# A change to a kernel

A Trainium2 kernel in Tile. Each change is traced through the code before it is run; then its result is given, and at the end why.

## The inputs

From the reference program:

~~~python
D_MODEL = 1024
BATCH = 1
SEQ = 128
DEPTH = 1
DEC_BATCH = 1
DEC_SEQ = 1024
PAST_LEN = 128
GRID_W = 64
NH_M = 4
DH_M = D_MODEL // NH_M
D_MLSTM = NH_M * DH_M
CHUNK = 64
N_Q = 8
N_KV = 2
G_Q = N_Q // N_KV
DH_A = 128
D_ATT_Q = N_Q * DH_A
D_ATT_KV = N_KV * DH_A
N_FREQ = DH_A // 4
ROPE_BASE = 10000.0
D_FF = 4 * D_MODEL
Q_BLOCK = 128
EPS = 1e-6
ALPHA = (2 * DEPTH) ** 0.25
BETA = (8 * DEPTH) ** -0.25
SPLITS = (D_MLSTM, D_MLSTM, D_MLSTM, D_MLSTM, 4 * NH_M, D_ATT_Q, D_ATT_KV, D_ATT_KV, D_MODEL, D_MODEL)
D_IN = sum(SPLITS)
kernel_name = 'hybrid_mlstm_gqa_dit_step'
_first_inputs = setup_inputs
_narrow_inputs = setup_inputs
~~~

The reference program's inputs, by name, type and shape:

~~~text
x_prompt: float32 [1, 128, 1024]
x_sample: float32 [1, 1024, 1024]
cache_k: float32 [1, 1, 128, 2, 128]
cache_v: float32 [1, 1, 128, 2, 128]
state_C: float32 [1, 1, 2, 4, 256, 256]
state_n: float32 [1, 1, 2, 4, 256]
state_m: float32 [1, 1, 2, 4]
c: float32 [1, 1024]
c_ctx: float32 [1024]
w_mod: float32 [1, 1024, 6144]
b_mod: float32 [1, 6144]
w_in: float32 [1, 1024, 7696]
b_gates: float32 [1, 16]
mlstm_norm_g: float32 [1, 1024]
q_norm_g: float32 [1, 128]
k_norm_g: float32 [1, 128]
w_bm: float32 [1, 1024, 1024]
w_ba: float32 [1, 1024, 1024]
w_out: float32 [1, 1024, 1024]
ln1_g: float32 [1, 1024]
ln1_b: float32 [1, 1024]
w_up: float32 [1, 1024, 4096]
w_down: float32 [1, 4096, 1024]
ln2_g: float32 [1, 1024]
ln2_b: float32 [1, 1024]
~~~

## The kernel

This version passes the check below. Parts that the changes do not touch are left out, as marked.

~~~python
from contextlib import ExitStack
import numpy as np
import concourse.bass as bass
import concourse.tile as tile
from concourse import mybir
from concourse._compat import with_exitstack
F32 = mybir.dt.float32
F32R = mybir.dt.float32r
AF = mybir.ActivationFunctionType
ALU = mybir.AluOpType
AX = mybir.AxisListType
D = 1024
KT = 8
NT = 9
NS = 8
TB = 384
NTB = 3
NH = 4
DH = 256
DFF = 4096
EPS = 1e-6
ALPHA = 2.0 ** 0.25
NEG = -1e30
RESERVE = 24.0
PRIME = 8
QM, KM, VM, OM, GT, QA, KA, VA, GM, GA = 0, 1024, 2048, 3072, 4096, 4112, 5136, 5392, 5648, 6672
@with_exitstack
def hybrid_step_kernel(
    ctx: ExitStack,
    tc: tile.TileContext,
    x_prompt, x_sample, cache_k, cache_v, state_C, state_n, state_m, c, c_ctx,
    w_mod, b_mod, w_in, b_gates, mlstm_norm_g, q_norm_g, k_norm_g, w_bm, w_ba, w_out,
    ln1_g, ln1_b, w_up, w_down, ln2_g, ln2_b,
    k_ident, k_sel, k_mask, k_cos, k_sin,
    y_prompt, y_sample, o_ck, o_cv, o_C, o_n, o_m,
):
    nc = tc.nc
    PSUM = bass.MemoryType.PSUM
    w_mod, w_in, w_bm, w_ba, w_out, w_up, w_down = (
        a[0] for a in (w_mod, w_in, w_bm, w_ba, w_out, w_up, w_down)
    )
    def pool(stack, name, bufs=1, **kw):
        return stack.enter_context(tc.tile_pool(name=name, bufs=bufs, reuse_waits="tile", **kw))
    def f(ap):
        return ap.bitcast(F32)
    cst = pool(ctx, "cst")
    tp = pool(ctx, "tp", 6)
    wp = pool(ctx, "wp", 4)
    rp = pool(ctx, "rp", 2)
    dr = pool(ctx, "dr", 1, space=bass.MemoryType.DRAM)
    def load(out, in_):
        nc.sync.dma_start(out=out, in_=in_)
    def store(out, in_):
        nc.sync.dma_start(out=out, in_=in_)
    def split(hi, lo, src):
        nc.scalar.activation(out=hi, in_=src, func=AF.Copy)
        nc.vector.tensor_tensor(out=lo, in0=src, in1=f(hi), op=ALU.subtract)
    def mm3(out, terms, start=True, stop=True):
        n = len(terms)
        for i, ((ah, al), (bh, bl)) in enumerate(terms):
            nc.tensor.matmul(out, lhsT=ah, rhs=bh, start=start and i == 0, stop=False)
            nc.tensor.matmul(out, lhsT=ah, rhs=bl, start=False, stop=False)
            nc.tensor.matmul(out, lhsT=al, rhs=bh, start=False, stop=stop and i == n - 1)
    def mm3g(out, terms, step, cost):
        n = len(terms)
        for i in range(0, n, step):
            mm3(out, terms[i:i + step], i == 0, i + step >= n)
            yield cost * step * 3
    def wslot(views, shape, wpool=None, tag="w"):
        raw = rp.tile([128, 1024], F32, tag="raw", name="raw")
        rv = raw[:].rearrange("p (k n) -> p k n", n=shape)
        for c0, ap in views:
            load(rv[:, :, c0:c0 + ap.shape[2]], ap)
        wpool = wpool or wp
        hi = wpool.tile([128, 1024], F32R, tag=tag + "h", name="wh")
        lo = wpool.tile([128, 1024], F32R, tag=tag + "l", name="wl")
        split(hi[:], lo[:], raw[:])
        return hi[:].rearrange("p (k n) -> p k n", n=shape), lo[:].rearrange("p (k n) -> p k n", n=shape)
    def kview(w):
        return w.rearrange("(k p) n -> p k n", p=128)
    def w_token(w, cols):
        v = kview(w)
        slots = []
        for q in range(4):
            views, c0 = [], 0
            for a, n in cols:
                views.append((c0, v[:, 2 * q:2 * q + 2, a:a + n]))
                c0 += n
            slots.append(wslot(views, 512))
        return [(slots[k // 2][0][:, k % 2, :], slots[k // 2][1][:, k % 2, :]) for k in range(KT)]
    def w_pair(w, a):
        v = kview(w)
        slots = [wslot([(0, v[:, 4 * q:4 * q + 4, a:a + 256])], 256) for q in range(2)]
        return [[(slots[k // 4][0][:, k % 4, 128 * m:128 * m + 128],
                  slots[k // 4][1][:, k % 4, 128 * m:128 * m + 128]) for k in range(KT)] for m in range(2)]
    def t_alloc():
        hi = tp.tile([128, KT, TB], F32R, tag="t", name="th")
        lo = tp.tile([128, KT, TB], F32R, tag="t", name="tl")
        return hi, lo
    def t_cols(t, k, s):
        o = (s % 3) * 128
        return t[0][:, k, o:o + 128], t[1][:, k, o:o + 128]
    ident = cst.tile([128, 128], F32, name="ident")
    sel = cst.tile([128, 2], F32, name="sel")
    mask = cst.tile([128, 2, 128], F32, name="mask")
    modT = cst.tile([128, 48, 2], F32, name="modT")
    sc1p = cst.tile([128, 8, 2], F32, name="sc1p")
    sc2p = cst.tile([128, 8, 2], F32, name="sc2p")
    bmT = cst.tile([128, 48], F32, name="bmT")
    silu = cst.tile([128, KT, 32], F32, name="silu")
    mg = cst.tile([128, 8], F32, name="mg")
    gq = cst.tile([128, 128], F32, name="gq")
    gk = cst.tile([128, 128], F32, name="gk")
    tmA = cst.tile([128, NT, 4, 4], F32, name="tmA")
    tmW = cst.tile([128, NT, 2, 4], F32, name="tmW")
    dec = cst.tile([128, 2, 4, NT], F32, name="dec")
    mhalf = cst.tile([128, 4], F32, name="mhalf")
    nc.gpsimd.memset(mhalf[:], -0.5)
    load(ident[:], k_ident)
    load(sel[:], k_sel)
    gmod = dr.tile([2, 2, 1024], F32, name="gmod")
    def mod_finish(n, ps, mmt, psx, tagx, brow, half=None):
        w = 512 if half is None else 256
        a = 512 * n + (half or 0) * 256
        if ps is not None:
            nc.vector.tensor_copy(out=mmt, in_=ps[:])
        if n // 2 in (2, 5):
            row = psx.tile([128, 512], F32, tag=tagx, name="modrow")
            nc.tensor.matmul(row[0:2, 0:w], lhsT=sel[:], rhs=mmt, start=True, stop=True)
            nc.vector.tensor_tensor(out=brow, in0=row[0:2, 0:w], in1=brow, op=ALU.add)
            store(gmod[n // 6, :, a % 1024:a % 1024 + w], brow)
        else:
            nb = w // 128
            b0 = a // 128
            mt = psx.tile([128, 4, 2], F32, tag=tagx, name="modt")
            for j in range(nb):
                nc.tensor.matmul(mt[:, j, :], lhsT=mmt[:, j * 128:j * 128 + 128], rhs=sel[:], start=True, stop=True)
            nc.vector.tensor_tensor(
                out=modT[:, b0:b0 + nb, :], in0=mt[:, 0:nb, :],
                in1=bmT[:, b0:b0 + nb].unsqueeze(2).to_broadcast([128, nb, 2]), op=ALU.add)
    wm = w_mod.rearrange("(p k) n -> p k n", k=KT)
    def xrow(s):
        return x_sample[0, 128 * s:128 * s + 128, :] if s < NS else x_prompt[0]
    st1 = ctx.enter_context(ExitStack())
    stg_ = ctx.enter_context(ExitStack())
    stf = ctx.enter_context(ExitStack())
    psg = pool(stg_, "psg", 2, space=PSUM, side="right")
    fmp = pool(stf, "fmp", 3, side="right")
    ps1 = pool(st1, "ps1", 1, space=PSUM)
    sts = st1.enter_context(ExitStack())
    stgs = [pool(sts, "stg", 2)]
    def gtile(shape=(128, 512)):
        return psg.tile(list(shape), F32, tag="g", name="g")
    def ttile(shape):
        return ps1.tile(list(shape), F32, tag="t", bufs=1, name="pt")
    def modulate(dst, s, srct, scp, sh0, tt):
        g = 0 if s < NS else 1
        for b in range(2):
            pt = tt([128, 4, 128])
            for j in range(4):
                k = 4 * b + j
                nc.tensor.transpose(pt[:, j, :], srct[:, k * 128:k * 128 + 128], ident[:])
            for j in range(4):
                k = 4 * b + j
                if j % 2:
                    nc.scalar.activation(out=dst[:, k, :], in_=pt[:, j, :], func=AF.Identity,
                                         bias=modT[:, sh0 + k, g:g + 1], scale=scp[:, k, g:g + 1])
                else:
                    nc.vector.tensor_scalar(dst[:, k, :], pt[:, j, :], scp[:, k, g:g + 1],
                                            modT[:, sh0 + k, g:g + 1], ALU.mult, ALU.add)
    rot = [0]
    def ctile(shape):
        tag, bufs = (("kv", 2), ("t", 1), ("kv", 2), ("s", 1))[rot[0] % 4]
        rot[0] += 1
        return ps1.tile(list(shape), F32, tag=tag, bufs=bufs, name="pc")
    hT = [t_alloc() for _ in range(NTB)]
    gw = ctx.enter_context(ExitStack())
    gwp = pool(gw, "gwp", 1)
    wgr = gwp.tile([128, KT, 16], F32, name="wgr")
    wgh = gwp.tile([128, KT, 4, 32], F32R, name="wgh")
    wgl = gwp.tile([128, KT, 4, 32], F32R, name="wgl")
    wz = gwp.tile([128, KT, 4, 32], F32, name="wz")
    IG = gwp.tile([36, 1152], F32, name="IG")
    FF = gwp.tile([36, 1152], F32, name="FF")
    bg = gwp.tile([128, 1], F32, name="bg")
    m0 = gwp.tile([36, 1], F32, name="m0")
    nc.gpsimd.memset(m0[:], 0.0)
    for j, src in enumerate((0, 8, 4, 12)):
        load(bg[32 * j:32 * j + 4, :], b_gates[0, src:src + 4].rearrange("(p o) -> p o", o=1))
    for d in range(2):
        load(m0[32 * d:32 * d + 4, :], state_m[0, 0, d].rearrange("(p o) -> p o", o=1))
    nc.gpsimd.memset(IG[:], 0.0)
    nc.gpsimd.memset(FF[:], 0.0)
    with ExitStack() as s0:
        p0 = pool(s0, "p0", 1)
        cT = p0.tile([128, KT, 2], F32, name="cT")
        load(cT[:, :, 0:1], c.rearrange("b (p k) -> p k b", k=KT))
        load(cT[:, :, 1:2], c_ctx.rearrange("(p k o) -> p k o", k=KT, o=1))
        sg = p0.tile([128, KT, 2], F32, name="sg")
        nc.gpsimd.memset(silu[:], 0.0)
        nc.scalar.activation(out=sg[:], in_=cT[:], func=AF.Sigmoid)
        nc.vector.tensor_tensor(out=silu[:, :, 0:2], in0=cT[:], in1=sg[:], op=ALU.mult)
        bml = p0.tile([48, 128], F32, name="bml")
        load(bml[:], b_mod[0].rearrange("(j p) -> j p", p=128))
        pb = ttile([128, 48])
        nc.tensor.transpose(pb[:], bml[:], ident[0:48, 0:48])
        nc.vector.tensor_copy(out=bmT[:], in_=pb[:])
        for n in (0, 2, 1, 3):
            ps = ctile([128, 512])
            for q in range(2):
                ch = p0.tile([128, 4, 512], F32, tag="ch", bufs=4, name="ch")
                load(ch[:], wm[:, 4 * q:4 * q + 4, 512 * n:512 * n + 512])
                for k in range(4):
                    nc.tensor.matmul(ps[32 * k:32 * k + 32, :], lhsT=silu[:, 4 * q + k, :], rhs=ch[:, k, :],
                                     start=q == 0, stop=q == 1)
            mmt = p0.tile([128, 512], F32, tag="mmt", bufs=2, name="mmt")[:]
            mod_finish(n, ps, mmt, ps1, "t", None)
        load(wgr[:], kview(w_in)[:, :, GT:GT + 16])
        nc.gpsimd.memset(wz[:], 0.0)
        for j, src in enumerate((0, 8, 4, 12)):
            nc.gpsimd.tensor_copy(out=wz[:, :, j, 0:4], in_=wgr[:, :, src:src + 4])
        split(wgh[:], wgl[:], wz[:])
        nc.vector.tensor_scalar(sc1p[:], modT[:, 8:16, :], 1.0, None, ALU.add)
        for s in range(NT):
            xt = p0.tile([128, D], F32, tag="xt", bufs=2, name="xt")
            load(xt[:], xrow(s))
            hf = p0.tile([128, KT, 128], F32, tag="hf", bufs=2, name="hf")
            modulate(hf, s, xt, sc1p, 0, ctile)
            o = (s % 3) * 128
            split(hT[s // 3][0][:, :, o:o + 128], hT[s // 3][1][:, :, o:o + 128], hf[:])
    load(mask[:], k_mask)
    load(mg[:], mlstm_norm_g[0].rearrange("(k p) -> p k", p=128))
    load(gq[:], q_norm_g.partition_broadcast(128).rearrange("p o d -> p (o d)"))
    load(gk[:], k_norm_g.partition_broadcast(128).rearrange("p o d -> p (o d)"))
    nc.gpsimd.tensor_scalar(gq[:], gq[:], float(128.0 ** -0.5), None, ALU.mult)
    kvd = [[dr.tile([128, 514], F32, name=f"kvd{h}_{s}") for s in range(NT)] for h in range(NH)]
    qd = [[dr.tile([128, 2, TB], F32, name=f"qd{h}_{b}") for b in range(NTB)] for h in range(NH)]
    hmd = [[dr.tile([128, 2, 128], F32, name=f"hmd{h}_{s}") for s in range(NT)] for h in range(NH)]
    ud = dr.tile([2, 2, 4, 1152], F32, name="ud")
    dd = dr.tile([2, 4, NT], F32, name="dd")
    qTd = [[dr.tile([128, 4, 128], F32, name=f"qTd{j}_{s}") for s in range(NT)] for j in range(2)]
    kTd = [dr.tile([128, 2, 128], F32, name=f"kTd{s}") for s in range(NT)]
    vd = [dr.tile([128, 256], F32, name=f"vd{s}") for s in range(NT)]
    gad = {nm: [[dr.tile([128, 2, TB], F32, name=f"{nm}{p}_{b}") for b in range(NTB)] for p in range(4)]
           for nm in ("om", "gm", "ga")}
    pad = [[dr.tile([128, 2, TB], F32, name=f"pa{p}_{b}") for b in range(NTB)] for p in range(4)]
    x1d = [dr.tile([128, D], F32, name=f"x1d{s}") for s in range(NT)]
    bsd = [[dr.tile([128, 2, 258], F32, name=f"bs{h}_{s}") for s in range(NS)] for h in range(NH)]
    C512, C384 = 0.2135, 0.16
    def proj_kv(h):
        w = w_token(w_in, [(KM + 256 * h, 256), (VM + 256 * h, 256)])
        yield 0
        for s in range(NT):
            g = gtile()
            yield from mm3g(g[:], [(t_cols(hT[s // 3], k, s), w[k]) for k in range(KT)], 2, C512)
            kv = stgs[-1].tile([128, 514], F32, tag="kv", name="kvs")
            nc.scalar.activation(out=kv[:, 0:512], in_=g[:], func=AF.Copy)
            nc.gpsimd.memset(kv[:, 512:513], 1.0)
            nc.gpsimd.memset(kv[:, 513:514], 0.0)
            store(kvd[h][s][:], kv[:])
    def proj_pair(a, dst):
        w = w_pair(w_in, a)
        yield 0
        for b in range(NTB):
            for m in range(2):
                g = gtile()
                yield from mm3g(g[:, 0:TB], [(w[m][k], (hT[b][0][:, k, :], hT[b][1][:, k, :])) for k in range(KT)], 2, C384)
                st = fmp.tile([128, TB], F32, tag="fm", name="fm")
                nc.scalar.activation(out=st[:], in_=g[:, 0:TB], func=AF.Copy)
                store(dst[b][:, m, :], st[:])
    def mod_late(n, half):
        a = 512 * n + 256 * half
        ps = gtile((128, 256))
        for q in range(2):
            raw = rp.tile([128, 1024], F32, tag="raw", name="raw")
            rv = raw[:].rearrange("p (k n) -> p k n", n=256)
            load(rv, wm[:, 4 * q:4 * q + 4, a:a + 256])
            for k in range(4):
                nc.tensor.matmul(ps[32 * k:32 * k + 32, :], lhsT=silu[:, 4 * q + k, :], rhs=rv[:, k, :], start=q == 0, stop=q == 1)
            yield 0.5
        brow = None
        if n // 2 in (2, 5):
            brow = stgs[-1].tile([128, 514], F32, tag="kv", name="brow")[0:2, 0:256]
            load(brow, b_mod[0, a:a + 256].partition_broadcast(2))
        mmt = stgs[-1].tile([128, 514], F32, tag="kv", name="mmt")[:, 0:256]
        nc.vector.tensor_copy(out=mmt, in_=ps[:])
        yield 0
        yield 0
        mod_finish(n, None, mmt, ps1, "t", brow, half)
    def run(gen):
        for _ in gen:
            pass
    with ExitStack() as sg_:
        gp = pool(sg_, "gp", 1)
        T1 = gp.tile([36, 1152], F32, name="T1")
        BB = gp.tile([36, 1152], F32, name="BB")
        MM = gp.tile([36, 1152], F32, name="MM")
        MI = gp.tile([36, NT], F32, name="MI")
        K1 = gp.tile([128, 1152], F32, name="K1")
        K2 = gp.tile([64, 1152], F32, name="K2")
        UW = gp.tile([36, 2, 1152], F32, name="UW")
        nc.gpsimd.memset(K2[:], 1.0)
        nc.gpsimd.memset(K2[:].rearrange("p (c t) -> p c t", t=128)[:, :, 0:1], 0.0)
        nc.gpsimd.memset(K1[:], 0.0)
        for b in range(NTB):
            g = gtile()
            mm3(g[:, 0:TB], [((wgh[:, k, :, :].rearrange("p g r -> p (g r)"), wgl[:, k, :, :].rearrange("p g r -> p (g r)")),
                              (hT[b][0][:, k, :], hT[b][1][:, k, :])) for k in range(KT)])
            for j, dst in enumerate((IG, FF)):
                r = 64 * j
                nc.vector.tensor_scalar(dst[0:4, b * TB:b * TB + TB], g[r:r + 4, 0:TB], bg[r:r + 4, :], None, ALU.add)
                r += 32
                if b < 2:
                    nc.vector.tensor_scalar(dst[32:36, 1024 - (b + 1) * TB:1024 - b * TB], g[r:r + 4, 0:TB][:, ::-1],
                                            bg[r:r + 4, :], None, ALU.add)
                else:
                    nc.vector.tensor_scalar(dst[32:36, 0:256], g[r:r + 4, 0:256][:, ::-1], bg[r:r + 4, :], None, ALU.add)
                    nc.vector.tensor_scalar(dst[32:36, 1024:1152], g[r:r + 4, 256:384][:, ::-1], bg[r:r + 4, :], None, ALU.add)
        run(proj_kv(0))
        run(proj_pair(QM, qd[0]))
        def cv(ap):
            return ap.rearrange("p (c t) -> p c t", t=128)
        nc.vector.scalar_tensor_tensor(out=T1[:], in0=FF[:], scalar=-1.0, in1=FF[:], op0=ALU.mult, op1=ALU.min)
        nc.scalar.activation(out=T1[:], in_=T1[:], func=AF.Exp)
        nc.scalar.activation(out=T1[:], in_=T1[:], func=AF.Ln, bias=1.0)
        nc.vector.scalar_tensor_tensor(out=FF[:], in0=FF[:], scalar=0.0, in1=T1[:], op0=ALU.min, op1=ALU.subtract)
        nc.vector.tensor_tensor_scan(BB[:], K2[0:36, :], FF[:], 0.0, ALU.mult, ALU.add)
        nc.vector.tensor_tensor_scan(MM[:, 0:1024], FF[:, 0:1024], IG[:, 0:1024], m0[:], ALU.add, ALU.max)
        nc.vector.tensor_tensor_scan(MM[:, 1024:1152], FF[:, 1024:1152], IG[:, 1024:1152], 0.0, ALU.add, ALU.max)
        nc.vector.tensor_tensor(out=IG[:], in0=IG[:], in1=BB[:], op=ALU.subtract)
        nc.vector.tensor_tensor(out=BB[:], in0=BB[:], in1=MM[:], op=ALU.subtract)
        nc.gpsimd.tensor_copy(out=MI[:, 0:1], in_=m0[:])
        nc.gpsimd.tensor_copy(out=MI[:, 1:8], in_=cv(MM[:])[:, 0:7, 127])
        nc.gpsimd.memset(MI[:, 8:9], 0.0)
        for d in range(2):
            store(o_m[0, 0, d].rearrange("(p o) -> p o", o=1), MM[32 * d:32 * d + 4, 1151:1152])
        def nat(dst, r, op):
            op(dst[r:r + 4, :], slice(0, 4), slice(0, 1152))
        def rows(src, dst, r0, op):
            op(dst[r0:r0 + 4], src[0:4, :])
            op(dst[r0 + 32:r0 + 36, 0:1024][:, ::-1], src[32:36, 0:1024])
            op(dst[r0 + 32:r0 + 36, 1024:1152][:, ::-1], src[32:36, 1024:1152])
        def ex(scale):
            return lambda o, i: nc.scalar.activation(out=o, in_=i, func=AF.Exp, scale=scale)
        nc.vector.tensor_tensor(out=cv(T1[:]), in0=cv(BB[:]), in1=MI[:].unsqueeze(2).to_broadcast([36, NT, 128]), op=ALU.add)
        rows(T1, UW[:, 1, :], 0, ex(1.0))
        decs = gp.tile([36, NT], F32, name="decs")
        nc.scalar.activation(out=decs[:], in_=cv(T1[:])[:, :, 127], func=AF.Exp)
        for d in range(2):
            store(dd[d], decs[32 * d:32 * d + 4, :])
        rows(BB, UW[:, 0, :], 0, lambda o, i: nc.vector.tensor_copy(out=o, in_=i))
        for q in range(2):
            for d in range(2):
                store(ud[q, d], UW[32 * d:32 * d + 4, q, :])
        nc.vector.tensor_tensor(out=cv(T1[:]), in0=cv(IG[:]), in1=cv(BB[:])[:, :, 127:128].to_broadcast([36, NT, 128]), op=ALU.add)
        rows(T1, K2, 0, ex(1.0))
        rows(IG, K1, 0, lambda o, i: nc.vector.tensor_copy(out=o, in_=i))
        rows(MM, K1, 64, ex(-1.0))
        load(dec[:].rearrange("p d h s -> p (d h s)"), dd[:].rearrange("d h s -> (d h s)").partition_broadcast(128))
        for s0_, n in ((0, 4), (4, 4), (8, 1)):
            pt = ttile([128, 4, 128])
            for i in range(n):
                nc.tensor.transpose(pt[:, i, :], K1[:, (s0_ + i) * 128:(s0_ + i) * 128 + 128], ident[:])
            nc.vector.tensor_copy(out=tmA[:, s0_:s0_ + n, :, :],
                                  in_=pt[:, 0:n, :].rearrange("p s (g r) -> p s g r", r=32)[:, :, :, 0:4])
            pt = ttile([128, 4, 64])
            for i in range(n):
                nc.tensor.transpose(pt[:, i, :], K2[:, (s0_ + i) * 128:(s0_ + i) * 128 + 128], ident[0:64, 0:64])
            nc.vector.tensor_scalar(tmW[:, s0_:s0_ + n, :, :],
                                    pt[:, 0:n, :].rearrange("p s (g r) -> p s g r", r=32)[:, :, :, 0:4],
                                    0.0625, None, ALU.mult)
    gw.close()
    sts.close()
    mp = pool(st1, "mp", 1)
    stgs.append(pool(st1, "stg2", 2))
    def mt(shape, tag, bufs=1, dt_=F32):
        return mp.tile(list(shape), dt_, tag=tag, bufs=bufs, name=tag)
    def load_kv(h, s):
        kv = mt([128, 514], "kvt", 2)
        load(kv[:], kvd[h][s][:])
        vh, vl = mt([128, 258], "vh", 2, F32R), mt([128, 258], "vl", 2, F32R)
        split(vh[:], vl[:], kv[:, 256:514])
        return kv, (vh, vl)
    def kv_update(kv, v, h, s, d):
        wk = mt([128, 256], "wk")
        nc.vector.tensor_scalar(wk[:], kv[:, 0:256], tmW[:, s, d, h:h + 1], None, ALU.mult)
        wh, wl = mt([128, 256], "wkh", 2, F32R), mt([128, 256], "wkl", 2, F32R)
        split(wh[:], wl[:], wk[:])
        out = []
        for m in range(2):
            ps = ps1.tile([128, 512], F32, tag="kv", bufs=2, name="kvp")
            sl = slice(128 * m, 128 * m + 128)
            mm3(ps[:, 0:258], [((wh[:, sl], wl[:, sl]), (v[0][:], v[1][:]))])
            out.append(ps)
        return out
    def load_state(dst, h, d):
        load(dst[:, :, 0:256], state_C[0, 0, d, h].rearrange("(k p) e -> p k e", p=128))
        load(dst[:, :, 256:257], state_n[0, 0, d, h].rearrange("(k p o) -> p k o", p=128, o=1))
        nc.gpsimd.memset(dst[:, :, 257:258], 0.0)
    def mlstm(h):
        cur = mt([128, 2, 258], "st", 3)
        load_state(cur, h, 1)
        store(bsd[h][7][:], cur[:])
        for s in range(7, 0, -1):
            kv, v = load_kv(h, s)
            ps = kv_update(kv, v, h, s, 1)
            nxt = mt([128, 2, 258], "st", 3)
            for m in range(2):
                nc.vector.scalar_tensor_tensor(out=nxt[:, m, :], in0=cur[:, m, :], scalar=dec[:, 1, h, 7 - s:8 - s],
                                               in1=ps[m][:, 0:258], op0=ALU.mult, op1=ALU.add)
            cur = nxt
            store(bsd[h][s - 1][:], cur[:])
# ... lines 413 to 416 left out
        def first(s):
            if s % 3 == 0:
                qt = mt([128, 2, TB], "qt", 2)
                load(qt[:], qd[h][s // 3][:])
                qts[s // 3] = qt
            kv, v = load_kv(h, s)
            uw = mt([128, 2, 2, 128], "uw", 2)
            for i in range(2):
                load(uw[:, i, :, :], ud[i, :, h, s * 128:s * 128 + 128].partition_broadcast(128))
            pt = ttile([128, 2, 128])
            for m in range(2):
                nc.tensor.transpose(pt[:, m, :], kv[:, 128 * m:128 * m + 128], ident[:])
            kT = mt([128, 2, 128], "kT", 2)
            nc.scalar.activation(out=kT[:], in_=pt[:], func=AF.Copy, scale=0.0625)
            pm = mt([128, 2, 128], "pm", 2)
            nc.gpsimd.tensor_tensor(out=pm[:], in0=uw[:, 0, :, :], in1=mask[:], op=ALU.add)
            for d in range(2):
                nc.scalar.activation(out=pm[:, d, :], in_=pm[:, d, :], func=AF.Exp, bias=tmA[:, s, d, h:h + 1])
            return kv, v, uw, kT, pm
        nxt_in = first(0)
        yield 1
        for s in range(NT):
            sample = s < NS
            kv, v, uw, kT, pm = nxt_in
            qo = (s % 3) * 128
            q = qts[s // 3][:, :, qo:qo + 128]
            sp = ps1.tile([128, 512], F32, tag="s", bufs=1, name="sp")
            for m in range(2):
                nc.tensor.matmul(sp[:, 0:128], lhsT=kT[:, m, :], rhs=q[:, m, :], start=m == 0, stop=m == 1)
            sT = mt([128, 2, 128], "sT")
            nc.vector.tensor_tensor(out=sT[:], in0=sp[:, 0:128].unsqueeze(1).to_broadcast([128, 2, 128]), in1=pm[:], op=ALU.mult)
            sh, sl = mt([128, 2, 128], "sh", 1, F32R), mt([128, 2, 128], "sl", 1, F32R)
            split(sh[:], sl[:], sT[:])
            if sample:
                bw = mt([128, 2, 258], "bw", 2)
# ... lines 452 to 455 left out
                qh, ql = mt([128, 2, 2, 128], "qh", 1, F32R), mt([128, 2, 2, 128], "ql", 1, F32R)
                split(qh[:], ql[:], qw[:])
                sts = []
                for nm, src in (("f", fw), ("b", bw)):
                    th, tl = mt([128, 2, 258], "sth" + nm, 1, F32R), mt([128, 2, 258], "stl" + nm, 1, F32R)
                    split(th[:], tl[:], src[:])
                    sts.append((th, tl))
            yield 1
            if s + 1 < NT:
                nxt_in = first(s + 1)
                yield 1
            op = ps1.tile([128, 2, 512], F32, tag="o", bufs=1, name="op")
            for d in range(2):
                terms = [((sh[:, d, :], sl[:, d, :]), (v[0][:], v[1][:]))]
                if sample:
                    terms += [((qh[:, d, m, :], ql[:, d, m, :]), (sts[d][0][:, m, :], sts[d][1][:, m, :])) for m in range(2)]
                mm3(op[:, d, 0:258], terms)
            r = mt([128, 2], "r", 2)
            nc.vector.tensor_tensor(out=r[:], in0=op[:, :, 256], in1=tmA[:, s, 2:4, h], op=ALU.max)
            nc.vector.scalar_tensor_tensor(out=r[:], in0=op[:, :, 256], scalar=-1.0, in1=r[:], op0=ALU.mult, op1=ALU.max)
            nc.vector.reciprocal(out=r[:], in_=r[:])
            ha = mt([128, 256], "ha")
            nc.scalar.activation(out=ha[:], in_=op[:, 0, 0:256], func=AF.Copy, scale=r[:, 0:1])
            hs = mt([128, 256], "hs")
            nc.vector.scalar_tensor_tensor(out=hs[:], in0=op[:, 1, 0:256], scalar=r[:, 1:2], in1=ha[:], op0=ALU.mult, op1=ALU.add)
            ss = mt([128, 1], "ss", 2)
            jk = mt([128, 256], "jk")
            nc.scalar.activation(out=jk[:], in_=hs[:], func=AF.Square, scale=0.0625, accum_out=ss[:])
            nc.gpsimd.tensor_scalar(ss[:], ss[:], EPS, None, ALU.add)
            nc.gpsimd.tensor_tensor(out=ss[:], in0=ss[:], in1=mhalf[:, 0:1], op=ALU.pow)
            nc.vector.tensor_scalar(hs[:], hs[:], ss[:], None, ALU.mult)
            yield 1
            if sample:
                if s < NS - 1:
                    ps = kv_update(kv, v, h, s, 0)
                    nxt = mt([128, 2, 258], "st", 3)
                    for m in range(2):
                        nc.vector.scalar_tensor_tensor(out=nxt[:, m, :], in0=fw[:, m, :], scalar=dec[:, 0, h, s:s + 1],
                                                       in1=ps[m][:, 0:258], op0=ALU.mult, op1=ALU.add)
                    fw = nxt
                    yield 1
            else:
                for d in range(2):
                    ps = kv_update(kv, v, h, s, d)
                    fin = mt([128, 2, 258], "st", 3)
                    for m in range(2):
                        nc.scalar.activation(out=fin[:, m, :], in_=ps[m][:, 0:258], func=AF.Copy)
                    store(o_C[0, 0, d, h].rearrange("(k p) e -> p k e", p=128), fin[:, :, 0:256])
                    store(o_n[0, 0, d, h].rearrange("(k p o) -> p k o", p=128, o=1), fin[:, :, 256:257])
                    yield 1
            pt = ttile([128, 2, 128])
            for m in range(2):
                nc.tensor.transpose(pt[:, m, :], hs[:, 128 * m:128 * m + 128], ident[:])
            ho = mt([128, 2, 128], "ho", 2)
            for m in range(2):
                nc.scalar.activation(out=ho[:, m, :], in_=pt[:, m, :], func=AF.Copy, scale=mg[:, 2 * h + m:2 * h + m + 1])
            store(hmd[h][s][:], ho[:])
            yield 1
    def qk_prep(ps, nh, gain, s, dst, cache_out=None):
        n = nh * 128
        xq = mt([128, 4, 128], "xq", 4)
# ... lines 517 to 541 left out
        def fin():
            pt = ttile([128, 4, 128])
            for i in range(nh):
                nc.tensor.transpose(pt[:, i, :], xq[:, i, :], ident[:])
            qs = mt([128, 4, 128], "qs")
            nc.scalar.activation(out=qs[:, 0:nh, :], in_=pt[:, 0:nh, :], func=AF.Copy)
            store(dst, qs[:, 0:nh, :])
# ... lines 549 to 562 left out
    def proj_q(j):
        yield from tok_prep(QA + 512 * j, lambda g, s: qk_prep(g, 4, gq, s, qTd[j][s][:]))
    def kva(g, s):
        va = mt([128, 256], "va", 1)
        nc.scalar.activation(out=va[:], in_=g[:, 256:512], func=AF.Copy)
        store(vd[s][:], va[:])
        if s == NS:
            store(o_cv[0, 0].rearrange("t h d -> t (h d)"), va[:])
        return qk_prep(g, 2, gk, s, kTd[s][:], o_ck[0, 0] if s == NS else None)
    FT, FP = 9 * 24 * C512, 6 * 24 * C384
# ... lines 573 to 609 left out
    def pull(t):
        while t > 0:
            x = next(fill, None)
            if x is None:
                return
            t -= x
            left[0] -= x
# ... lines 617 to 620 left out
        for _ in mlstm(h):
# ... lines 622 to 628 left out
    def at(shape, tag, bufs=1, dt_=F32):
        return ap_.tile(list(shape), dt_, tag=tag, bufs=bufs, name=tag)
    def t2(shape):
        return psg.tile(list(shape), F32, tag="g", name="t2")
    KH = at([128, 2, 1152], "kh", 1, F32R)
    KL = at([128, 2, 1152], "kl", 1, F32R)
    VH = at([128, NT, 256], "vh", 1, F32R)
    VL = at([128, NT, 256], "vl", 1, F32R)
    def prologue():
# ... lines 638 to 650 left out
        pt = t2([128, 2, 128])
# ... lines 652 to 666 left out
        pkv.extend([wp.tile([128, 1024], F32R, tag="wh", name="pkh"), wp.tile([128, 1024], F32R, tag="wl", name="pkl")])
        split(pkv[0][:, 0:512], pkv[1][:, 0:512], pf[:, 0:512])
    pkv = []
    def gsplit(hi, lo, src):
        nc.gpsimd.tensor_copy(out=hi, in_=src)
        nc.gpsimd.tensor_tensor(out=lo, in0=src, in1=f(hi), op=ALU.subtract)
    def haT_out(hq, c0, pv):
        done_, n = 0, pv.shape[1]
        while done_ < n:
            b, o = divmod(c0 + done_, TB)
            w = min(n - done_, TB - o)
            split(haT[b][0][:, hq, o:o + w], haT[b][1][:, hq, o:o + w], pv[:, done_:done_ + w])
            done_ += w
    def load_q(hq, s0, n):
        q = at([128, 2, 128], "qf", 2)
        for i in range(n):
            load(q[:, i, :], qTd[hq // 4][s0 + i][:, hq % 4, :])
        return q
    qblk, pblk, pexp = {}, {}, {}
    units = [(b, hq, i) for b in range(4) for hq in range(8) for i in range(2)]
    def att_s(u):
# ... lines 688 to 694 left out
        sa = ps2.tile([128, 2, 512], F32, tag="sa", bufs=2, name="sa")
        sb = ps2.tile([128, 512], F32, tag="sb", bufs=1, name="sb")
        for ch in (2, 0, 1):
# ... lines 698 to 713 left out
    def att_t(u, g):
        b, hq, i = units[u]
        if i == 0:
            pblk[u // 2, g] = (at([128, 3, 256], "ph", 6, F32R), at([128, 3, 256], "pl", 6, F32R))
        hi, lo = pblk[u // 2, g]
        pt = t2([128, 3, 128])
        for k in range(3):
            kt = 3 * g + k
            nc.tensor.transpose(pt[:, k, :], pexp[u][:, kt * 128:kt * 128 + 128], ident[:])
        split(hi[:, :, i * 128:i * 128 + 128], lo[:, :, i * 128:i * 128 + 128], pt[:])
    def att_v(n):
        b, hq, _ = units[2 * n]
        j = hq // 4
        pv = ps2.tile([128, 512], F32, tag="v", bufs=1, name="pv")
        for kt in range(NT):
            hi, lo = pblk[n, kt // 3]
            sl = slice(128 * j, 128 * j + 128)
            mm3(pv[:, 0:256], [((VH[:, kt, sl], VL[:, kt, sl]), (hi[:, kt % 3, :], lo[:, kt % 3, :]))], kt == 0, kt == NT - 1)
            yield
        haT_out(hq, 256 * b, pv[:, 0:256])
        yield
# ... lines 735 to 750 left out
        pt = t2([128, 512])
# ... lines 752 to 761 left out
    def prompt_all():
        for hq in range(8):
            yield from att_prompt(hq)
    def step(gen, n):
        for _ in range(n):
            if gen is not None:
                next(gen, None)
# ... lines 769 to 775 left out
    haT.extend(t_alloc() for _ in range(NTB))
    pr = prompt_all()
    NU = len(units)
# ... lines 779 to 805 left out
    def dt_(shape, tag, bufs=1, ty=F32):
        return dp.tile(list(shape), ty, tag=tag, bufs=bufs, name=tag)
    def g3t(shape=(128, 512)):
        return ps3.tile(list(shape), F32, tag="g", name="g3")
    def t3(shape):
        return ps3t.tile(list(shape), F32, tag="t", name="t3")
    def resident(w, feature):
        v = kview(w)
        out = []
        for q in range(8):
            wpl = wp if q < 4 else xw
            if feature:
                p, half = q // 2, q % 2
                out.append(wslot([(0, v[:, 4 * half:4 * half + 4, 256 * p:256 * p + 256])], 256, wpl))
            else:
                half, kq = q // 4, q % 4
                out.append(wslot([(0, v[:, 2 * kq:2 * kq + 2, 512 * half:512 * half + 512])], 512, wpl))
        return out
    def feat(ws, m, k):
        hi, lo = ws[2 * (m // 2) + k // 4]
        c0 = 128 * (m % 2)
        return hi[:, k % 4, c0:c0 + 128], lo[:, k % 4, c0:c0 + 128]
# ... lines 828 to 838 left out
    def make_hmo(b, t):
        for h in range(NH):
            om = dt_([128, 2, TB], "m", 8)
            hm = dt_([128, 2, TB], "m", 8)
            load(om[:], gad["om"][h][b][:])
            for i in range(3):
                load(hm[:, :, 128 * i:128 * i + 128], hmd[h][3 * b + i][:])
            nc.scalar.activation(out=om[:], in_=om[:], func=AF.Sigmoid)
            nc.vector.tensor_tensor(out=om[:], in0=om[:], in1=hm[:], op=ALU.mult)
            split(t[0][:, 2 * h:2 * h + 2, :], t[1][:, 2 * h:2 * h + 2, :], om[:])
    def x_alloc():
        return (t2x.tile([128, KT, TB], F32R, tag="x", name="xh"), t2x.tile([128, KT, TB], F32R, tag="x", name="xl"))
# ... lines 851 to 870 left out
    def ln_stats(st, mk):
        mv = mk([128, 2], "bmv", 2)
        nc.vector.bn_aggr(out=mv[:], in_=st[:].rearrange("p a b -> p (a b)"))
        rs = mk([128, 1], "brs", 2)
        nc.gpsimd.tensor_scalar(rs[:], mv[:, 1:2], EPS, None, ALU.add)
        nc.gpsimd.tensor_tensor(out=rs[:], in0=rs[:], in1=mhalf[:, 0:1], op=ALU.pow)
        return mv, rs
    def layer_norm(y, mk, gain, bias):
        st = mk([128, 2, 6], "bst", 2)
        for i in range(2):
            nc.vector.bn_stats(out=st[:, i, :], in_=y[:, 512 * i:512 * i + 512])
        mv, rs = ln_stats(st, mk)
        nc.vector.tensor_scalar(y, y, mv[:, 0:1], rs[:], ALU.subtract, ALU.mult)
        nc.gpsimd.tensor_tensor(out=y, in0=y, in1=gain, op=ALU.mult)
        nc.vector.tensor_tensor(out=y, in0=y, in1=bias, op=ALU.add)
    x1s = []
    def modulate2(s):
        if s % 3 == 0:
            h2T.append(t_alloc())
        hf = dt_([128, KT, 128], "m", 8)
        modulate(hf, s, x1s[s], sc2p, 24, t3)
        o = (s % 3) * 128
        split(h2T[s // 3][0][:, :, o:o + 128], h2T[s // 3][1][:, :, o:o + 128], hf[:])
# ... lines 894 to 903 left out
        xt = dt_([128, D], "m", 8)
# ... lines 905 to 925 left out
    def ft(shape, tag, bufs=1, ty=F32):
        return fp.tile(list(shape), ty, tag=tag, bufs=bufs, name=tag)
    NFB = DFF // 256
    wdv = kview(w_down)
    def up(fb, mid=None, each=None):
# ... lines 931 to 933 left out
        for b in range(NTB):
            if b == 2 and mid:
                mid()
            for m in range(2):
                g = ps4.tile([128, 512], F32, tag="u", name="u4")
# ... lines 939 to 947 left out
    def down(fbs, parts, last):
        ws = [(a, m, wslot([(0, wdv[:, 2 * fb + m:2 * fb + m + 1, :])], 1024)) for fb, a in zip(fbs, parts) for m in range(2)]
        for s in range(NT):
# ... lines 951 to 953 left out
            for half in range(2):
                cs = slice(512 * half, 512 * half + 512)
                g = ps4.tile([128, 512], F32, tag="d", name="d4")
# ... lines 957 to 973 left out
    def residual(s):
        if not g2t:
            for g in range(2):
                t = ft([128, D], f"g2{g}")
                load(t[:], gmod[1, g, :].partition_broadcast(128))
                g2t.append(t)
        x1 = ft([128, D], "x1")
        load(x1[:], x1d[s][:])
        y = acc[:, s, :]
        nc.vector.tensor_tensor(out=y, in0=y, in1=g2t[0 if s < NS else 1][:], op=ALU.mult)
        nc.vector.scalar_tensor_tensor(out=y, in0=x1[:], scalar=ALPHA, in1=y, op0=ALU.mult, op1=ALU.add)
# ... lines 985 to 1001 left out
    acc = accp.tile([128, NT, D], F32, name="acc")
# ... lines 1003 to 1007 left out
    def some():
        for _ in range(2):
            if todo:
                residual(todo.pop(0))
# ... lines 1012 to 1014 left out
    l2 = tp.tile([128, 2, D], F32, tag="t", name="l2")
# ... lines 1016 to 1019 left out
_INS = ['x_prompt', 'x_sample', 'cache_k', 'cache_v', 'state_C', 'state_n', 'state_m', 'c', 'c_ctx',
        'w_mod', 'b_mod', 'w_in', 'b_gates', 'mlstm_norm_g', 'q_norm_g', 'k_norm_g', 'w_bm', 'w_ba', 'w_out',
        'ln1_g', 'ln1_b', 'w_up', 'w_down', 'ln2_g', 'ln2_b']
_OUTS = [((1, 128, 1024), 'float32'), ((1, 1024, 1024), 'float32'), ((1, 1, 128, 2, 128), 'float32'),
# ... lines 1024 to 1026 left out
    ident = np.eye(128, dtype=np.float32)
    sel = np.zeros((128, 2), np.float32)
# ... lines 1029 to 1031 left out
    mask = np.zeros((128, 2, 128), np.float32)
# ... lines 1033 to 1043 left out
def kernel(**inputs):
# ... lines 1045 to 1050 left out
    for name, a in [(k, inputs[k]) for k in _INS] + _constants():
        a = np.ascontiguousarray(a)
        arrays[f"in_{name}_dram"] = a
        args.append(nc.dram_tensor(f"in_{name}_dram", a.shape, _mybir.dt.from_np(a.dtype), kind="ExternalInput").ap())
    for i, (shape, dtype) in enumerate(_OUTS):
        dt = _mybir.dt.from_np(np.dtype(dtype))
        args.append(nc.dram_tensor(f"out_{i}_dram", shape, dt, kind="ExternalOutput").ap())
# ... lines 1058 to 1062 left out
~~~

## The check

Each version is built for the chip and then run in the instruction-level simulator with its race detector on. The run must end, and the outputs must be finite and agree with the reference within bounds. A version can fail by a data race, a semaphore race, a deadlock, NaN or inf, wrong values, a read of memory that it has not written, or a refusal by the build. The simulator fills memory that was never written with NaN and refuses most reads of bytes that still belong to an earlier tile. Tile gives a tile its slot at its first write; tiles of one tag take their slots in the order in which the code first writes them, while other ready work may be reordered; a deadlock over slots is found when the kernel is built. The race detector takes semaphore waits and drains, with what follows from them, as order. Queue order serves between TensorE's matmuls and transposes, except in the row-tile case below; on another engine it does not order a compute instruction's write after an earlier compute instruction's read, whatever the distance. It also counts as data races, when nothing orders them, two engines on one PSUM bank and 32-partition quadrant, reads included; two matmuls from different row tiles of one tiling mode into one bank and quadrant; and two Pool instructions in which different Q7 cores both read or both write the same 16 partitions, the cores being counted from each operand's start partition. A wait on an engine's compute instruction covers its earlier compute instructions. Most reads of SBUF or PSUM bytes last written under another tensor's name are refused, padding included.

## Change 1, to the kernel above

~~~diff
--- before.py
+++ after.py
@@ -116,8 +116,6 @@
     dec = cst.tile([128, 2, 4, NT], F32, name="dec")
     mhalf = cst.tile([128, 4], F32, name="mhalf")
     nc.gpsimd.memset(mhalf[:], -0.5)
-    load(ident[:], k_ident)
-    load(sel[:], k_sel)
     gmod = dr.tile([2, 2, 1024], F32, name="gmod")
     def mod_finish(n, ps, mmt, psx, tagx, brow, half=None):
         w = 512 if half is None else 256
@@ -170,69 +168,9 @@
                                             modT[:, sh0 + k, g:g + 1], ALU.mult, ALU.add)
     rot = [0]
     def ctile(shape):
-        tag, bufs = (("kv", 2), ("t", 1), ("kv", 2), ("s", 1))[rot[0] % 4]
+        tag, bufs = (("kv", 2), ("t", 1), ("kv", 2))[rot[0] % 3]
         rot[0] += 1
         return ps1.tile(list(shape), F32, tag=tag, bufs=bufs, name="pc")
-    hT = [t_alloc() for _ in range(NTB)]
-    gw = ctx.enter_context(ExitStack())
-    gwp = pool(gw, "gwp", 1)
-    wgr = gwp.tile([128, KT, 16], F32, name="wgr")
-    wgh = gwp.tile([128, KT, 4, 32], F32R, name="wgh")
-    wgl = gwp.tile([128, KT, 4, 32], F32R, name="wgl")
-    wz = gwp.tile([128, KT, 4, 32], F32, name="wz")
-    IG = gwp.tile([36, 1152], F32, name="IG")
-    FF = gwp.tile([36, 1152], F32, name="FF")
-    bg = gwp.tile([128, 1], F32, name="bg")
-    m0 = gwp.tile([36, 1], F32, name="m0")
-    nc.gpsimd.memset(m0[:], 0.0)
-    for j, src in enumerate((0, 8, 4, 12)):
-        load(bg[32 * j:32 * j + 4, :], b_gates[0, src:src + 4].rearrange("(p o) -> p o", o=1))
-    for d in range(2):
-        load(m0[32 * d:32 * d + 4, :], state_m[0, 0, d].rearrange("(p o) -> p o", o=1))
-    nc.gpsimd.memset(IG[:], 0.0)
-    nc.gpsimd.memset(FF[:], 0.0)
-    with ExitStack() as s0:
-        p0 = pool(s0, "p0", 1)
-        cT = p0.tile([128, KT, 2], F32, name="cT")
-        load(cT[:, :, 0:1], c.rearrange("b (p k) -> p k b", k=KT))
-        load(cT[:, :, 1:2], c_ctx.rearrange("(p k o) -> p k o", k=KT, o=1))
-        sg = p0.tile([128, KT, 2], F32, name="sg")
-        nc.gpsimd.memset(silu[:], 0.0)
-        nc.scalar.activation(out=sg[:], in_=cT[:], func=AF.Sigmoid)
-        nc.vector.tensor_tensor(out=silu[:, :, 0:2], in0=cT[:], in1=sg[:], op=ALU.mult)
-        bml = p0.tile([48, 128], F32, name="bml")
-        load(bml[:], b_mod[0].rearrange("(j p) -> j p", p=128))
-        pb = ttile([128, 48])
-        nc.tensor.transpose(pb[:], bml[:], ident[0:48, 0:48])
-        nc.vector.tensor_copy(out=bmT[:], in_=pb[:])
-        for n in (0, 2, 1, 3):
-            ps = ctile([128, 512])
-            for q in range(2):
-                ch = p0.tile([128, 4, 512], F32, tag="ch", bufs=4, name="ch")
-                load(ch[:], wm[:, 4 * q:4 * q + 4, 512 * n:512 * n + 512])
-                for k in range(4):
-                    nc.tensor.matmul(ps[32 * k:32 * k + 32, :], lhsT=silu[:, 4 * q + k, :], rhs=ch[:, k, :],
-                                     start=q == 0, stop=q == 1)
-            mmt = p0.tile([128, 512], F32, tag="mmt", bufs=2, name="mmt")[:]
-            mod_finish(n, ps, mmt, ps1, "t", None)
-        load(wgr[:], kview(w_in)[:, :, GT:GT + 16])
-        nc.gpsimd.memset(wz[:], 0.0)
-        for j, src in enumerate((0, 8, 4, 12)):
-            nc.gpsimd.tensor_copy(out=wz[:, :, j, 0:4], in_=wgr[:, :, src:src + 4])
-        split(wgh[:], wgl[:], wz[:])
-        nc.vector.tensor_scalar(sc1p[:], modT[:, 8:16, :], 1.0, None, ALU.add)
-        for s in range(NT):
-            xt = p0.tile([128, D], F32, tag="xt", bufs=2, name="xt")
-            load(xt[:], xrow(s))
-            hf = p0.tile([128, KT, 128], F32, tag="hf", bufs=2, name="hf")
-            modulate(hf, s, xt, sc1p, 0, ctile)
-            o = (s % 3) * 128
-            split(hT[s // 3][0][:, :, o:o + 128], hT[s // 3][1][:, :, o:o + 128], hf[:])
-    load(mask[:], k_mask)
-    load(mg[:], mlstm_norm_g[0].rearrange("(k p) -> p k", p=128))
-    load(gq[:], q_norm_g.partition_broadcast(128).rearrange("p o d -> p (o d)"))
-    load(gk[:], k_norm_g.partition_broadcast(128).rearrange("p o d -> p (o d)"))
-    nc.gpsimd.tensor_scalar(gq[:], gq[:], float(128.0 ** -0.5), None, ALU.mult)
     kvd = [[dr.tile([128, 514], F32, name=f"kvd{h}_{s}") for s in range(NT)] for h in range(NH)]
     qd = [[dr.tile([128, 2, TB], F32, name=f"qd{h}_{b}") for b in range(NTB)] for h in range(NH)]
     hmd = [[dr.tile([128, 2, 128], F32, name=f"hmd{h}_{s}") for s in range(NT)] for h in range(NH)]
@@ -290,6 +228,120 @@
     def run(gen):
         for _ in gen:
             pass
+    hT = [t_alloc() for _ in range(NTB)]
+    gw = ctx.enter_context(ExitStack())
+    gwp = pool(gw, "gwp", 1)
+    wgr = gwp.tile([128, KT, 16], F32, name="wgr")
+    wgh = gwp.tile([128, KT, 4, 32], F32R, name="wgh")
+    wgl = gwp.tile([128, KT, 4, 32], F32R, name="wgl")
+    IG = gwp.tile([36, 1152], F32, name="IG")
+    FF = gwp.tile([36, 1152], F32, name="FF")
+    bg = gwp.tile([128, 1], F32, name="bg")
+    m0 = gwp.tile([36, 1], F32, name="m0")
+    nc.gpsimd.memset(silu[:], 0.0)
+    nc.gpsimd.memset(m0[:], 0.0)
+    nc.gpsimd.memset(IG[:], 0.0)
+    nc.gpsimd.memset(FF[:], 0.0)
+    def gate_mm(g, b, ks, start, stop):
+        mm3(g[:, 0:TB], [((wgh[:, k, :, :].rearrange("p g r -> p (g r)"), wgl[:, k, :, :].rearrange("p g r -> p (g r)")),
+                          (hT[b][0][:, k, :], hT[b][1][:, k, :])) for k in ks], start, stop)
+    with ExitStack() as s0:
+        p0 = pool(s0, "p0", 1)
+        cT = p0.tile([128, KT, 2], F32, name="cT")
+        load(cT[:, :, 0:1], c.rearrange("b (p k) -> p k b", k=KT))
+        load(cT[:, :, 1:2], c_ctx.rearrange("(p k o) -> p k o", k=KT, o=1))
+        sg = p0.tile([128, KT, 2], F32, name="sg")
+        nc.scalar.activation(out=sg[:], in_=cT[:], func=AF.Sigmoid)
+        nc.vector.tensor_tensor(out=silu[:, :, 0:2], in0=cT[:], in1=sg[:], op=ALU.mult)
+        bml = p0.tile([48, 128], F32, name="bml")
+        def mod_load(n, q):
+            ch = p0.tile([128, 4, 512], F32, tag="ch", bufs=4, name="ch")
+            load(ch[:], wm[:, 4 * q:4 * q + 4, 512 * n:512 * n + 512])
+            return ch
+        def mod_mm(n, chs):
+            ps = ps1.tile([128, 512], F32, tag="kv", bufs=2, name="pm")
+            for q in range(2):
+                for k in range(4):
+                    nc.tensor.matmul(ps[32 * k:32 * k + 32, :], lhsT=silu[:, 4 * q + k, :], rhs=chs[q][:, k, :],
+                                     start=q == 0, stop=q == 1)
+            mmt = p0.tile([128, 4, 128], F32, tag="hf", bufs=2, name="mmt")[:].rearrange("p a b -> p (a b)")
+            mod_finish(n, ps, mmt, ps1, "t", None)
+        c0 = [mod_load(0, q) for q in range(2)]
+        load(sel[:], k_sel)
+        load(bml[:], b_mod[0].rearrange("(j p) -> j p", p=128))
+        load(ident[:], k_ident)
+        c2 = [mod_load(2, q) for q in range(2)]
+        load(wgr[:], kview(w_in)[:, :, GT:GT + 16])
+        for j, src in enumerate((0, 8, 4, 12)):
+            load(bg[32 * j:32 * j + 4, :], b_gates[0, src:src + 4].rearrange("(p o) -> p o", o=1))
+        for d in range(2):
+            load(m0[32 * d:32 * d + 4, :], state_m[0, 0, d].rearrange("(p o) -> p o", o=1))
+        pb = ttile([128, 48])
+        nc.tensor.transpose(pb[:], bml[:], ident[0:48, 0:48])
+        nc.vector.tensor_copy(out=bmT[:], in_=pb[:])
+        mod_mm(0, c0)
+        mod_mm(2, c2)
+        nc.vector.tensor_scalar(sc1p[:, 0:4, :], modT[:, 8:12, :], 1.0, None, ALU.add)
+        wz = p0.tile([128, D], F32, tag="xt", bufs=2, name="wz")[:].rearrange("p (k j r) -> p k j r", k=KT, j=4)
+        nc.gpsimd.memset(wz, 0.0)
+        for j, src in enumerate((0, 8, 4, 12)):
+            nc.gpsimd.tensor_copy(out=wz[:, :, j, 0:4], in_=wgr[:, :, src:src + 4])
+        split(wgh[:], wgl[:], wz)
+        xT = p0.tile([128, 4, 1152], F32, name="xT")
+        for s in range(NT):
+            g = 0 if s < NS else 1
+            o = (s % 3) * 128
+            xt = p0.tile([128, D], F32, tag="xt", bufs=2, name="xt")
+            load(xt[:], xrow(s))
+            hf = p0.tile([128, 4, 128], F32, tag="hf", bufs=2, name="hf")
+            for b in range(2):
+                pt = ctile([128, 4, 128])
+                for j in range(4):
+                    k = 4 * b + j
+                    nc.tensor.transpose(pt[:, j, :], xt[:, k * 128:k * 128 + 128], ident[:])
+                if b:
+                    nc.scalar.activation(out=xT[:, :, 128 * s:128 * s + 128], in_=pt[:], func=AF.Copy)
+                    continue
+                for j in range(4):
+                    if j % 2:
+                        nc.scalar.activation(out=hf[:, j, :], in_=pt[:, j, :], func=AF.Identity,
+                                             bias=modT[:, j, g:g + 1], scale=sc1p[:, j, g:g + 1])
+                    else:
+                        nc.vector.tensor_scalar(hf[:, j, :], pt[:, j, :], sc1p[:, j, g:g + 1],
+                                                modT[:, j, g:g + 1], ALU.mult, ALU.add)
+            split(hT[s // 3][0][:, 0:4, o:o + 128], hT[s // 3][1][:, 0:4, o:o + 128], hf[:])
+        c1 = [mod_load(1, q) for q in range(2)]
+        c3 = [mod_load(3, q) for q in range(2)]
+        kv0 = proj_kv(0)
+        next(kv0)
+        go = ps1.tile([128, 2, 512], F32, tag="o", bufs=1, name="go")
+        gs = ps1.tile([128, 512], F32, tag="s", bufs=1, name="gs")
+        gg = [go[:, 0, :], go[:, 1, :], gs[:]]
+        for b in range(2):
+            gate_mm(gg[b], b, range(4), True, False)
+        mod_mm(1, c1)
+        mod_mm(3, c3)
+        gate_mm(gg[2], 2, range(4), True, False)
+        nc.vector.tensor_scalar(sc1p[:, 4:8, :], modT[:, 12:16, :], 1.0, None, ALU.add)
+        for b in range(NTB):
+            cuts = ((0, TB, 0),) if b < 2 else ((0, 256, 0), (256, TB, 1))
+            for k in range(4, KT):
+                hf = p0.tile([128, 4, 128], F32, tag="hf", bufs=2, name="hf")[:].rearrange("p a b -> p (a b)")
+                for lo_, hi_, g in cuts:
+                    src = xT[:, k - 4, b * TB + lo_:b * TB + hi_]
+                    if k < 6:
+                        nc.vector.tensor_scalar(hf[:, lo_:hi_], src, sc1p[:, k, g:g + 1], modT[:, k, g:g + 1],
+                                                ALU.mult, ALU.add)
+                    else:
+                        nc.scalar.activation(out=hf[:, lo_:hi_], in_=src, func=AF.Identity,
+                                             bias=modT[:, k, g:g + 1], scale=sc1p[:, k, g:g + 1])
+                split(hT[b][0][:, k, :], hT[b][1][:, k, :], hf[:, 0:TB])
+            gate_mm(gg[b], b, range(4, KT), False, True)
+    load(mask[:], k_mask)
+    load(mg[:], mlstm_norm_g[0].rearrange("(k p) -> p k", p=128))
+    load(gq[:], q_norm_g.partition_broadcast(128).rearrange("p o d -> p (o d)"))
+    load(gk[:], k_norm_g.partition_broadcast(128).rearrange("p o d -> p (o d)"))
+    nc.gpsimd.tensor_scalar(gq[:], gq[:], float(128.0 ** -0.5), None, ALU.mult)
     with ExitStack() as sg_:
         gp = pool(sg_, "gp", 1)
         T1 = gp.tile([36, 1152], F32, name="T1")
@@ -303,9 +355,7 @@
         nc.gpsimd.memset(K2[:].rearrange("p (c t) -> p c t", t=128)[:, :, 0:1], 0.0)
         nc.gpsimd.memset(K1[:], 0.0)
         for b in range(NTB):
-            g = gtile()
-            mm3(g[:, 0:TB], [((wgh[:, k, :, :].rearrange("p g r -> p (g r)"), wgl[:, k, :, :].rearrange("p g r -> p (g r)")),
-                              (hT[b][0][:, k, :], hT[b][1][:, k, :])) for k in range(KT)])
+            g = gg[b]
             for j, dst in enumerate((IG, FF)):
                 r = 64 * j
                 nc.vector.tensor_scalar(dst[0:4, b * TB:b * TB + TB], g[r:r + 4, 0:TB], bg[r:r + 4, :], None, ALU.add)
@@ -316,7 +366,7 @@
                 else:
                     nc.vector.tensor_scalar(dst[32:36, 0:256], g[r:r + 4, 0:256][:, ::-1], bg[r:r + 4, :], None, ALU.add)
                     nc.vector.tensor_scalar(dst[32:36, 1024:1152], g[r:r + 4, 256:384][:, ::-1], bg[r:r + 4, :], None, ALU.add)
-        run(proj_kv(0))
+        run(kv0)
         run(proj_pair(QM, qd[0]))
         def cv(ap):
             return ap.rearrange("p (c t) -> p c t", t=128)
~~~

### Trace

1. Hunks in order.
 - The early loads of `ident` and `sel` go.
 - `ctile` rotates over `kv`, `t`, `kv`, no longer `s`.
 - The first-phase block (hT, gwp, p0, gate weights, modulation) leaves its place.
 - It returns after `run`. `wz` is now an `xt`-tag tile and `mmt` an `hf`-tag tile. The new pieces are `xT`, `mod_load`, `mod_mm`, `gate_mm`, `go`, `gs`, and an early `next(kv0)`.
 - The gate loop takes `g = gg[b]` in place of a `gtile` and its matmuls.
 - `run(kv0)` replaces `run(proj_kv(0))`.

2. Names. `proj_kv` and `proj_pair` close over `hT`, which is assigned after their definitions but before `next(kv0)`. `kvd`, `C512` and `stgs` also exist by then. The new kernel-level `c0` does not collide: `wslot`, `w_token` and `feat` bind their own. `modulate` stays for `modulate2`.

3. Moved loads. Who writes `ident` and `sel` before their first reads? `load(sel[:], k_sel)` and `load(ident[:], k_ident)` come in program order before `nc.tensor.transpose(pb[:], bml[:], ident[0:48, 0:48])` and before `mod_mm(0, c0)`, whose `mod_finish` reads `sel`. Tile derives the waits from those accesses. `silu` is fully cleared on Pool, then columns 0:2 are written by Vector, then the matmuls read it. The memset of `m0` precedes its loads in code, so that write-after-write is ordered the right way.

4. Modulation indices.
 - n=0 gives `b0`=0 and fills modT 0:4.
 - n=2 fills 8:12, and `sc1p[:, 0:4]` reads exactly 8:12.
 - n=1 fills 4:8.
 - n=3 fills 12:16, and `sc1p[:, 4:8]` reads 12:16.

 In the s loop the first half uses modT[:, j] with j in 0..3, all written. In the late loop k in 4..7 uses modT[:, k] and sc1p[:, k], both written by then. No unwritten column is read.

5. `xT` coverage. For s=0 the b=1 trip writes columns 0:128 of all four planes; s=4 writes 512:640; s=8 writes 1024:1152. The planes hold k=4..7, read as `k - 4`. For b=2 the cuts are 768:1024 with g=0 and 1024:1152 with g=1, and s=8 is the prompt, so the group is right. The late `hf` holds 512 columns, of which 0:384 are written and `hf[:, 0:TB]` reads 384. For b=2, 0:256 plus 256:384 covers the read.

6. Gate accumulation. `go` takes two banks, `gs` one, so each of the three groups owns a whole bank. Each opens with start at k=0 and stays open across `mod_mm(1)` and `mod_mm(3)`. Can those clear the open groups' bits? The Trainium skill's page on PSUM says a first matmul clears the 2 KiB bank on the quadrants it writes, and only that bank. `mod_mm` writes `kv` banks and `mod_finish` the `t` bank, so the partial sums survive. The second `gate_mm` passes start False and stop True, k=4..7: 12 matmuls added to the first 12. The total matches the old 24.

7. PSUM budget: psg 2, `kv` 2, `t` 1, `s` 1, `o` 2, making 8 banks. `gg[2]` is opened after `mod_mm(3)`; nothing else writes `s` meanwhile, since `ctile` dropped that tag. The later Vector reads of `g[r:r + 4, ...]` follow all matmuls on the bank. Vector on `go` bank 0 beside TensorE on `go` bank 1 touches different banks.

8. Row tiles. Every new matmul contracts 128 partitions. The 48-row transpose of `bml` goes alone into a `t` tile that Vector reads before the slot passes on. Different row tiles do not overlap in one bank.

9. Slots and deadlock.
 - `ch`, 4 slots: c0 and c2 fill them; c1 and c3 wait for the matmuls of `mod_mm(0)` and `mod_mm(2)`, already in the code.
 - `xt`, 2 slots: wz, xt0, then xt1 waits for one of them to be released; the split of wz needs only `wgr` and Pool work.
 - `hf`, 2 slots: mmt0, mmt2, nine hf, mmt1, mmt3, twelve hf; each owner's last reader precedes the next demand.
 - `raw`, 2 slots, with `wh`/`wl`, 4 each: `next(kv0)` takes four weight slots whose splits depend only on their loads. The next weight request comes from `proj_pair`, after `run(kv0)` has issued the last use.
 - `kv` PSUM: the last `ctile` owners are read before `mod_mm(1)` takes one.

 No owner's release waits on a later request of its own tag.

10. The `t` tag in tp: the first write of th0, then tl0, happens in the split at s=0, th1/tl1 at s=3, th2/tl2 at s=6, six slots for six tiles. The late split writes planes 4..7 of tiles still live. Gate matmuls on planes 0..3 and the later writes are disjoint, and `proj_kv` reads hT only after `next(kv0)` resumes in `run(kv0)`.

11. SBUF in bytes while p0 is open, padded to 32.
 - cst: 512+32+1024+384+64+64+192+1024+32+512+512+576+288+288+32 = 5536.
 - tp 73728; wp 32768; rp 8192; fmp 4608; stg 2×2080 = 4160.
 - gwp: 512+4096+4096+4608+4608+32+32 = 17984.
 - p0: 64+64+512+32768+4096+8192+18432 = 64128.

 The total is 211104. The Trainium skill's page on SBUF gives 224 KiB less 16 KiB of scratch per partition, about 208 KiB. That leaves about 1,700 bytes, so the pools fit, narrowly. The page's figure is approximate, which leaves some risk. The later gp pool holds about 32 KiB and is smaller than p0.

12. Operand legality. Pool touches only `wz`, `wgr`, `silu`, `m0`, `IG`, `FF`: all SBUF. `wz` is 1024 columns viewed 8×4×32 and matches `wgh`. `xT` is copied from one PSUM bank by ScalarE as 4×128 into a strided SBUF view. The new Pool instructions all start at partition 0, so each 16-partition group keeps its own core. The two-input Vector subtract in `split` starts both inputs at partition 0.

13. Weighing. No value, order or slot fault turned up. The riskiest new access is the accumulation left open in `go` and `gs`, closed by `gate_mm(gg[b], b, range(4, KT), False, True)` into banks that no other tile holds. The remaining doubt is the margin of about 1,700 bytes, which would show as a build refusal. The forecast is a pass.

Verdict before the run: it passes the check (chance of passing: 83 in 100).

### Result

The version passed the check.

## Why change 1 passed

A near version deadlocked:

~~~text
DeadlockException: Deadlock detected!
Tile modt_658 (needed by I-659, InstMatmult from kernel.py::135) is waiting for a slot of tag 't' of pool 'ps1' (bufs=1); all of that tag's slots are held by pc_621.
Tile g_845 (needed by I-846, InstMatmult from kernel.py::61) is waiting for a slot of tag 'g' (without tag= or offset=, a tile's tag is its name) of pool 'psg' (bufs=2); all of that tag's slots are held by g_622, g_815.
Tile raw_1373 (needed by I-1374, InstDMACopy from kernel.py::52) is waiting for a slot of tag 'raw' (without tag= or offset=, a tile's tag is its name) of pool 'rp' (bufs=2); all of that tag's slots are held by raw_1085, raw_1091.
[cut]
~~~

From that version to this one:

~~~diff
--- before.py
+++ after.py
@@ -169,5 +169,5 @@
     rot = [0]
     def ctile(shape):
-        tag, bufs = (("kv", 2), ("t", 1), ("kv", 2), ("s", 1))[rot[0] % 4]
+        tag, bufs = (("kv", 2), ("t", 1), ("kv", 2))[rot[0] % 3]
         rot[0] += 1
         return ps1.tile(list(shape), F32, tag=tag, bufs=bufs, name="pc")
@@ -260,5 +260,5 @@
             return ch
         def mod_mm(n, chs):
-            ps = ctile([128, 512])
+            ps = ps1.tile([128, 512], F32, tag="kv", bufs=2, name="pm")
             for q in range(2):
                 for k in range(4):
@@ -315,5 +315,7 @@
         kv0 = proj_kv(0)
         next(kv0)
-        gg = [ctile([128, 512]) for _ in range(2)] + [gtile()]
+        go = ps1.tile([128, 2, 512], F32, tag="o", bufs=1, name="go")
+        gs = ps1.tile([128, 512], F32, tag="s", bufs=1, name="gs")
+        gg = [go[:, 0, :], go[:, 1, :], gs[:]]
         for b in range(2):
             gate_mm(gg[b], b, range(4), True, False)
~~~

The place where this could break most easily is the pair of half-finished gate sums. `gate_mm(gg[b], b, range(4), True, False)` opens them, and they stay live until the Vector reads after the late `gate_mm(gg[b], b, range(4, KT), False, True)`. That late call needs hT planes 4 to 7. Those planes need `modT` from `mod_mm(1, c1)` and `mod_mm(3, c3)`, whose `mod_finish` takes a `modt` tile of tag `t` (one slot).

The near version made two of the sums with `ctile`, and the message says `pc_621` holds all of tag `t` while `modt_658` waits. The sum therefore waits for `modT`, and `modT` waits for the sum's slot. The rule comes from the message: a tile needs a free slot of its tag.

Its third sum, `gtile()`, is likely `g_622`, holding one of the two `g` slots. `g_815` and the `raw` wait are likely consequences.

This version takes `go` from tag `o` and `gs` from tag `s`. Within the printed code no other tile asks for those tags before the sums are read, so `t`, `kv` and `g` keep turning over.

On a chip. No chip run of this version is shown, and a pass in the simulator leaves that open.

The trace in hindsight. Steps 6 and 7 decided it: the sums sit in `o` and `s`, while `mod_mm` uses `kv` and `mod_finish` uses `t`. The cycle through `t` was not named; step 9 covers it only by "No owner's release waits on a later request", which holds for requests of the owner's own tag.

Step 6 is false in "Each opens with start at k=0 and stays open across `mod_mm(1)` and `mod_mm(3)`": only `gg[0]` and `gg[1]` do, since `gg[2]` opens after `mod_mm(3, c3)`, as step 7 says. Step 12 is false in "Pool touches only `wz`, `wgr`, `silu`, `m0`, `IG`, `FF`": the moved block also scales `gq` on Pool, from partition 0.

The SBUF sum recounts to 211104 bytes, about 1,700 below about 212,800. The pass settles that the build had room.

To carry over. When a change leaves a PSUM accumulation open across other work, check that nothing needed to finish it asks for a slot of the accumulator's own tag, above all a tag with one buffer.
